# GpSimd-queue DMA trials (casting and accumulating into float32r) beside the first head group, with a self-check folded into the outputs

A Trainium2 kernel in raw Bass, reviewed for correctness before it was run.

## The reference

~~~python
import math
import jax, jax.numpy as jnp
from jax import lax
import numpy as np
D_MODEL = 1024
BATCH = 1
SEQ = 512
DEPTH = 1
DEC_BATCH = 8
DEC_SEQ = 8
PAST_LEN = 4096
PAGE_SIZE = 128
GLA_HEADS = 4
GLA_DK = (D_MODEL // 2) // GLA_HEADS
GLA_DV = D_MODEL // GLA_HEADS
GLA_GATE_RANK = 16
GLA_TAU = 16.0
HGRN_EXPAND = 128
HGRN_HEADS = D_MODEL // HGRN_EXPAND
HGRN_DV = D_MODEL // HGRN_HEADS
LB_FLOOR = 1e-20
D_FF = ((8 * D_MODEL // 3 + 255) // 256) * 256
CHUNK = 64
EPS = 1e-6
SPLIT_SIZES = (
    GLA_HEADS * GLA_DK,
    GLA_HEADS * GLA_DK,
    GLA_HEADS * GLA_DV,
    GLA_HEADS * GLA_DV,
    GLA_GATE_RANK,
    HGRN_HEADS * HGRN_EXPAND,
    HGRN_HEADS * HGRN_EXPAND,
    HGRN_HEADS * HGRN_DV,
    HGRN_HEADS * HGRN_DV,
    D_MODEL,
    D_MODEL,
)
D_IN = sum(SPLIT_SIZES)
kernel_name = "gla_hgrn2_parallel_decoder_step"
def rms_norm(x, w):
    xf = x.astype(jnp.float32)
    y = xf * lax.rsqrt(jnp.mean(xf * xf, axis=-1, keepdims=True) + EPS)
    return (y * w.astype(jnp.float32)).astype(x.dtype)
def chunked_gated_linear(q, k, v, log_a, s0):
    B, L, H, dk = q.shape
    dv = v.shape[-1]
    c = math.gcd(L, CHUNK)
    n = L // c
    def to_chunks(t):
        return t.astype(jnp.float32).reshape(B, n, c, H, t.shape[-1]).transpose(1, 0, 3, 2, 4)
    causal = jnp.tril(jnp.ones((c, c), dtype=bool))[None, None, :, :, None]
    def step(S, inp):
        qc, kc, vc, gc = inp
        b = jnp.cumsum(gc, axis=2)
        o_inter = jnp.einsum('bhtk,bhkv->bhtv', qc * jnp.exp(b), S)
        diff = b[:, :, :, None, :] - b[:, :, None, :, :]
        decay = jnp.where(causal, jnp.exp(jnp.where(causal, diff, 0.0)), 0.0)
        scores = jnp.einsum('bhtk,bhsk,bhtsk->bhts', qc, kc, decay)
        o = o_inter + jnp.einsum('bhts,bhsv->bhtv', scores, vc)
        b_last = b[:, :, -1:, :]
        S_new = jnp.exp(b_last[:, :, 0, :])[..., None] * S + jnp.einsum(
            'bhsk,bhsv->bhkv', kc * jnp.exp(b_last - b), vc)
        return S_new, o
    S_fin, o = lax.scan(step, s0.astype(jnp.float32),
                        (to_chunks(q), to_chunks(k), to_chunks(v), to_chunks(log_a)))
    o = o.transpose(1, 0, 3, 2, 4).reshape(B, L, H, dv)
    return o, S_fin
def head_norm_gate(o, w, gate):
    y = o * lax.rsqrt(jnp.mean(o * o, axis=-1, keepdims=True) + EPS) * w.astype(jnp.float32)
    B, L, H, d = o.shape
    g = jax.nn.silu(gate.astype(jnp.float32)).reshape(B, L, H, d)
    return (y * g).reshape(B, L, H * d)
def token_mix(h, w_in_l, w_lr2_l, b_lr_l, gla_onorm_l, log_lb_l, log1m_lb_l,
              hgrn_onorm_l, w_out_l, s_gla, s_hg):
    B, L, _ = h.shape
    split_points = [int(p) for p in np.cumsum(SPLIT_SIZES)[:-1]]
    proj = h @ w_in_l
    (gq, gk, gv, gg, glr, hq, hf, hi, hg, ga, gb) = jnp.split(proj, split_points, axis=-1)
    q = gq.reshape(B, L, GLA_HEADS, GLA_DK) * (GLA_DK ** -0.5)
    k = gk.reshape(B, L, GLA_HEADS, GLA_DK)
    v = gv.reshape(B, L, GLA_HEADS, GLA_DV)
    log_a = jax.nn.log_sigmoid((glr @ w_lr2_l + b_lr_l).astype(jnp.float32)) / GLA_TAU
    log_a = log_a.reshape(B, L, GLA_HEADS, GLA_DK)
    o_gla, s_gla_new = chunked_gated_linear(q, k, v, log_a, s_gla)
    o_gla = head_norm_gate(o_gla, gla_onorm_l, gg)
    z = hf.astype(jnp.float32)
    log_f = jnp.logaddexp(log_lb_l, log1m_lb_l + jax.nn.log_sigmoid(z))
    key = jnp.exp(log1m_lb_l + jax.nn.log_sigmoid(-z))
    q2 = hq.reshape(B, L, HGRN_HEADS, HGRN_EXPAND)
    k2 = key.reshape(B, L, HGRN_HEADS, HGRN_EXPAND)
    lf = log_f.reshape(B, L, HGRN_HEADS, HGRN_EXPAND)
    v2 = hi.reshape(B, L, HGRN_HEADS, HGRN_DV)
    o_hg, s_hg_new = chunked_gated_linear(q2, k2, v2, lf, s_hg)
    o_hg = head_norm_gate(o_hg, hgrn_onorm_l, hg)
    merged = (jax.nn.sigmoid(ga.astype(jnp.float32)) * o_gla
              + jax.nn.sigmoid(gb.astype(jnp.float32)) * o_hg).astype(h.dtype)
    return merged @ w_out_l, s_gla_new, s_hg_new
def swiglu(h, w_ffn_in_l, w_ffn_out_l):
    a, u = jnp.split(h @ w_ffn_in_l, 2, axis=-1)
    return (jax.nn.silu(a) * u) @ w_ffn_out_l
def setup_inputs(seed: int = 0) -> dict:
    key = jax.random.key(seed)
    ks = jax.random.split(key, 16)
    f32 = jnp.float32
    nrm = lambda k, s, sc: jax.random.normal(k, s, f32) * sc
    gain = lambda k, s: 1.0 + 0.05 * jax.random.normal(k, s, f32)
    return {
        "x_prompt": nrm(ks[0], (BATCH, SEQ, D_MODEL), 1.0),
        "x_sample": nrm(ks[1], (DEC_BATCH, DEC_SEQ, D_MODEL), 1.0),
        "state_gla": nrm(ks[2], (DEPTH, DEC_BATCH, GLA_HEADS, GLA_DK, GLA_DV), 0.5),
        "state_hgrn": nrm(ks[3], (DEPTH, DEC_BATCH, HGRN_HEADS, HGRN_EXPAND, HGRN_DV), 0.5),
        "norm_mix_pre": gain(ks[4], (DEPTH, D_MODEL)),
        "norm_mix_post": gain(ks[5], (DEPTH, D_MODEL)),
        "norm_ffn_pre": gain(ks[6], (DEPTH, D_MODEL)),
        "norm_ffn_post": gain(ks[7], (DEPTH, D_MODEL)),
        "w_in": nrm(ks[8], (DEPTH, D_MODEL, D_IN), D_MODEL ** -0.5),
        "gla_w_lr2": nrm(ks[9], (DEPTH, GLA_GATE_RANK, GLA_HEADS * GLA_DK), GLA_GATE_RANK ** -0.5),
        "gla_b_lr": nrm(ks[10], (DEPTH, GLA_HEADS * GLA_DK), 0.1),
        "gla_onorm": gain(ks[11], (DEPTH, GLA_DV)),
        "hgrn_lb": nrm(ks[12], (DEPTH, HGRN_HEADS * HGRN_EXPAND), 0.5),
        "hgrn_onorm": gain(ks[13], (DEPTH, HGRN_DV)),
        "w_out": nrm(ks[14], (DEPTH, D_MODEL, D_MODEL), D_MODEL ** -0.5),
        "w_ffn_in": nrm(jax.random.fold_in(ks[15], 0), (DEPTH, D_MODEL, 2 * D_FF), D_MODEL ** -0.5),
        "w_ffn_out": nrm(jax.random.fold_in(ks[15], 1), (DEPTH, D_FF, D_MODEL), D_FF ** -0.5),
    }
def reference(x_prompt, x_sample, state_gla, state_hgrn, norm_mix_pre, norm_mix_post,
              norm_ffn_pre, norm_ffn_post, w_in, gla_w_lr2, gla_b_lr, gla_onorm,
              hgrn_lb, hgrn_onorm, w_out, w_ffn_in, w_ffn_out):
    sm = jax.nn.softmax(hgrn_lb.astype(jnp.float32), axis=0)
    lb = jnp.cumsum(sm, axis=0) - sm[0:1]
    lb = jnp.clip(lb, 0.0, 1.0 - 1e-6)
    log_lb = jnp.log(jnp.maximum(lb, LB_FLOOR))
    log1m_lb = jnp.log1p(-lb)
    B = x_prompt.shape[0]
    zero_gla = jnp.zeros((B, GLA_HEADS, GLA_DK, GLA_DV), jnp.float32)
    zero_hg = jnp.zeros((B, HGRN_HEADS, HGRN_EXPAND, HGRN_DV), jnp.float32)
    xp, xs = x_prompt, x_sample
    gla_p, gla_s, hg_p, hg_s = [], [], [], []
    for l in range(DEPTH):
        def layer(x, s_gla, s_hg):
            m, s_gla_new, s_hg_new = token_mix(
                rms_norm(x, norm_mix_pre[l]), w_in[l], gla_w_lr2[l], gla_b_lr[l],
                gla_onorm[l], log_lb[l], log1m_lb[l], hgrn_onorm[l], w_out[l], s_gla, s_hg)
            h = x + rms_norm(m, norm_mix_post[l])
            f = swiglu(rms_norm(h, norm_ffn_pre[l]), w_ffn_in[l], w_ffn_out[l])
            return h + rms_norm(f, norm_ffn_post[l]), s_gla_new, s_hg_new
        xp, sgp, shp = layer(xp, zero_gla, zero_hg)
        xs, sgs, shs = layer(xs, state_gla[l], state_hgrn[l])
        gla_p.append(sgp); gla_s.append(sgs); hg_p.append(shp); hg_s.append(shs)
    return (xp, xs, jnp.stack(gla_p), jnp.stack(gla_s), jnp.stack(hg_p), jnp.stack(hg_s))
_drawn_inputs = setup_inputs
def setup_inputs(seed=0):
    import zlib
    import numpy as np
    out = dict(_drawn_inputs(seed))
    spreads = {}
    factors = {}
    for name, (base, spread) in spreads.items():
        noise = np.random.default_rng([zlib.crc32(name.encode()), seed]).standard_normal(out[name].shape)
        drawn = base * np.exp(spread * noise) if base else spread * noise
        out[name] = __import__('jax').numpy.asarray(drawn.astype(out[name].dtype))
    for name, factor in factors.items():
        out[name] = (out[name] * factor).astype(out[name].dtype)
    return out
~~~

## The kernel before

This version passed the check below.

Parts that the change does not touch are left out, as marked.

~~~python
from contextlib import ExitStack
import concourse.bass as bass
import concourse.mybir as mybir
ALU = mybir.AluOpType
ACT = mybir.ActivationFunctionType
F32 = mybir.dt.float32
F32R = mybir.dt.float32r
I32 = mybir.dt.int32
P = 128
D = 1024
KT = D // P
TP, NB, SL = 512, 8, 8
TS = NB * SL
T = TP + TS
HT = T // 2
C = 128
NC = TP // C
NT = NC + 1
GH, HH = 4, 8
GR, DVG = 16, 256
FF = 2816
FT = FF // P
EPS = 1e-6
TAU = 16.0
LEVELS = (1, 2, 4, 8, 16, 32, 64)
STRIP = 32
NL = len(LEVELS)
G = GH
ENDS = [0]
for _w in (512, 512, 1024, 1024, GR, 1024, 1024, 1024, 1024, 1024, 1024):
    ENDS.append(ENDS[-1] + _w)
GQ, GK, GV, GG, GLR, HQ, HF, HI, HG, GA, GB = ENDS[:-1]
UNITS = [(HF, 256, 0), (HF, 256, 1), (GK, 128, 0), (GQ, 128, 0), (HQ, 256, 0), (HQ, 256, 1),
# ... lines 34 to 36 left out
NU = len(UNITS)
GATE0 = 10
UB = 1 + G * NU
UC = UB + D // P
HALF = D // 2
KPAIRS = FT // 2
ND = 2 * KPAIRS
ORDER = (NC, 0, 1, 2, 3)
OUT_BANK = ((0, 1, 2, 3, 4), (5, 6, 7, 0, 1))
TURN_BANK = (2, 4, 6, 2, 4)
SET = ((6, 7, 2, 3), (0, 1, 4, 5))
F_BANK = {(0, 4): 6, (0, 0): 7, (0, 1): 2, (0, 2): 3, (0, 3): 0, (1, 4): 1, (1, 0): 4, (1, 1): 5, (1, 2): 6, (1, 3): 7}
PRODUCTS = {"m1": ("a11", "b11"), "m2": ("a12", "b21"), "m3": ("s4", "b22"), "m4": ("a22", "t4"),
            "m5": ("s1", "t1"), "m6": ("s2", "t2"), "m7": ("s3", "t3")}
FIRST_TURN = ("m6", "m5", "m7", "m4", "m3")
TURN = ("m1", "m6", "m7", "m5", "m2", "m4", "m3")
PAIR_ORDER = ([(0, "m1"), (0, "m2"), (1, "m1"), (1, "m2")] + [(i, m) for i in (0, 1) for m in (FIRST_TURN if i == 0 else TURN[1:4] + TURN[5:])]
              + [(i, m) for i in range(2, FT) for m in TURN])
PRODUCT_NO = {im: r for r, im in enumerate(PAIR_ORDER)}
BANK = {"m1": 0, "m2": 0, "m5": 1, "m3": 1, "m6": 2, "m7": 3, "m4": 3}
STARTS = ("m1", "m5", "m6", "m7")
FIRST = {(0, "g2"): 1, (0, "g0"): 2, (0, "g3"): 3, (0, "g1"): 4, (1, "g0"): 5}
FIRST_GROUPS = len(FIRST)
GROUPS = ("g0", "g3", "g2", "g1")
GROUP_OF = {"b11": ("g0", 0), "b21": ("g0", 1), "t2": ("g3", 0), "t4": ("g3", 1), "b22": ("g1", 0), "t1": ("g2", 0), "t3": ("g2", 1)}
X_ORDER = ("a11", "a12", "s2", "s1", "s3", "a22", "s4")
X_PLACE = {"a11": 0, "a12": 1, "a22": 2, "s1": 3, "s2": 4, "s3": 5, "s4": 6}
# ... lines 64 to 73 left out
GSLOT, GOWNER, SPARE = group_slots()
D_SLOTS = (SPARE, GSLOT[FT - 1, "g2"], GSLOT[FT - 1, "g0"], GSLOT[FT - 1, "g3"])
NRAW, NSPL = 2, 3
NOW = {2: ["decay"], 6: ["diag"], 7: ["level0", "v0"], 8: ["level1", "v1"], 9: ["level2", "v2"],
       10: ["level3", "v3"], 11: ["level4"], 12: ["level5"], 13: ["level6"], 14: ["kt0", "kt1"], 15: ["ds0", "ds1"],
       16: ["o0"], 17: ["o1", "ss0"]}
EARLY = {0: ["o2", "ss1"], 1: ["o3", "ss2"], 2: ["ss3"]}
LATE = {3: ["norm0", "norm1", "norm2"]}
LAST = {2: ["norm0"], 3: ["norm1", "norm2"]}
NTAIL = 6
# ... lines 84 to 86 left out
SLOTS = [(j, n) for j in range(G + 1) for n in range(NU if j < G else NTAIL)]
NO = {}
# ... lines 89 to 91 left out
def build(nc, x_prompt, x_sample, state_gla, state_hgrn, norm_mix_pre, norm_mix_post, norm_ffn_pre,
          norm_ffn_post, w_in, gla_w_lr2, gla_b_lr, gla_onorm, hgrn_lb, hgrn_onorm, w_out, w_ffn_in,
          w_ffn_out, y_prompt, y_sample, gla_prompt, gla_sample, hgrn_prompt, hgrn_sample):
    keep = ExitStack()
    def sb(name, shape, dt=F32, on=None):
        return (on or keep).enter_context(nc.sbuf_tensor(name, shape, dt))
    def sem(name):
        return keep.enter_context(nc.semaphore(name))
    x_hi = sb("x_hi", [P, KT, T], F32R)
    x_lo = sb("x_lo", [P, KT, T], F32R)
    w_raw_t = sb("w_raw_t", [P, NRAW, KT, P])
    w_hi_t = sb("w_hi_t", [P, NSPL, KT, P], F32R)
    w_lo_t = sb("w_lo_t", [P, NSPL, KT, P], F32R)
    ident = sb("ident", [P, P])
    eps_c = sb("eps_c", [P, 1])
    one_c = sb("one_c", [P, 1])
    gain = sb("gain", [P, 2, KT])
    stat = sb("stat", [P, 2, NT])
    h_t = sb("h_t", [P, NT, D])
    ps = keep.enter_context(nc.psum_tensor("ps", [P, 8, 512], F32))
    def proj(u):
        return ps[:, 2 * (u % 2):2 * (u % 2) + 2, 0:HT]
    def out_bank(half, c):
        return ps[:, OUT_BANK[half][c], :]
    def slot(r):
        return ps[:, 4 + 2 * (r % 2):6 + 2 * (r % 2), :].rearrange("p a b -> p (a b)")
    def halves(ap):
        return ap.rearrange("p (a b) -> p a b", a=2)
    w_raw = [sem(f"w_raw{i}") for i in range(NRAW)]
    w_hi = sem("w_hi")
    w_lo = sem("w_lo")
    low_s = sem("low_s")
    unit_done = sem("unit_done")
    unit_free = sem("unit_free")
    step_done = sem("step_done")
    step_free = [sem("step_free0"), sem("step_free1")]
    small = sem("small")
# ... lines 129 to 146 left out
    qk_in = sem("qk_in")
    lvl = sem("lvl")
    qs = sem("qs")
    dec_s = sem("dec_s")
    a_s = sem("a_s")
    v_in = sem("v_in")
    k_tok = sem("k_tok")
    sp_s = sem("sp_s")
    kblk_s = sem("kblk_s")
    ss_s = sem("ss_s")
    gate_in = sem("gate_in")
    gate_s = sem("gate_s")
    o_sq = sem("o_sq")
    sq_sum = sem("sq_sum")
    rst = sem("rst")
    merged_s = sem("merged_s")
    m_hi = sem("m_hi")
    m_lo = sem("m_lo")
    v2 = lambda w: w.rearrange("o (k p) n -> p (o k) n", p=P)
    win_v, wout_v, wf1_v, wf2_v = v2(w_in), v2(w_out), v2(w_ffn_in), v2(w_ffn_out)
    xp_v = x_prompt.rearrange("o (c p) d -> c p (o d)", p=P)
    xs_v = x_sample.rearrange("b t d -> (b t) d")
    yp_v = y_prompt.rearrange("o (c p) d -> c p (o d)", p=P)
    ys_v = y_sample.rearrange("b t d -> (b t) d")
    tok = lambda c: P if c < NC else TS
    gla_v = lambda t: t.rearrange("o b h k v -> k (o b h) v").rearrange("k (b h) v -> k h b v", h=GH)
    hgrn_v = lambda t: t.rearrange("o b h k v -> k (o b h) v").rearrange("k (b h) v -> k h b v", h=HH)
    head = lambda t, i: t[:, i:i + 1, :, :].rearrange("k o b v -> k (o b) v")
    def load_unit(eng, u, src, nk=KT):
        eng.dma_start(w_raw_t[:, u % NRAW, 0:nk, :], src).then_inc(w_raw[u % NRAW], 16)
    def rows(t):
        return t.rearrange("p k n -> p (k n)").rearrange("p (a n) -> p a n", a=2)
    def load_out(eng, u):
        half, kp = divmod(u - UB, KT // 2)
        eng.dma_start(rows(w_raw_t[:, u % NRAW, :, :]),
                      wout_v[:, 2 * kp:2 * kp + 2, half * HALF:(half + 1) * HALF]).then_inc(w_raw[u % NRAW], 16)
    def loaded(u):
        return 16 * (u // NRAW + 1)
# ... lines 185 to 187 left out
    def split_lo(u, nk=KT):
        nc.vector.tensor_tensor(w_lo_t[:, u % NSPL, 0:nk, :], w_raw_t[:, u % NRAW, 0:nk, :],
                                w_hi_t[:, u % NSPL, 0:nk, :].bitcast(F32), ALU.subtract).then_inc(w_lo, 1)
    def unit_passes(u, out, hi, lo, nk=KT, first=True, last=True, ready=None):
        todo = [(w, x, k) for k in range(nk) for w, x in ((w_lo_t, hi), (w_hi_t, lo), (w_hi_t, hi))]
# ... lines 193 to 203 left out
    A = lambda name, shape, dt=F32: sb(name, shape, dt, sa)
    Am = A("Am", [P, NC * 3, C])
    As = A("As", [P, 3, TS])
    Q = A("Q", [P, 3, T])
    O = A("O", [P, 4, T])
# ... lines 209 to 211 left out
    B = A("B", [P, 3, T])
    Z = A("Z", [P, 3, T])
    K = A("K", [P, 3, T])
    glr = A("glr", [4 * GR, T])
    wlr4 = A("wlr4", [4 * GR, GH * P])
    mask = A("mask", [P, NL, C // 2])
    k_t = A("k_t", [P, NT, 3 * P])
    v_t = A("v_t", [P, NT, 4 * P])
    sp_t = A("sp_t", [P, NC, 4 * P])
    ssg = h_t[:, 0:2, :].rearrange("p a (b v) -> p (a b) v", v=DVG)
    ssh = h_t[:, 2:4, :].rearrange("p a (b h v) -> p (a b) h v", h=2, v=P)
    blr4 = A("blr4", [P, GH])
    ones = A("ones", [P, P])
    rowm = A("rowm", [TS, NB])
    tick = A("tick", [1, 1])
    onm = A("onm", [P, 3])
    lb = A("lb", [P, 6, HH])
    dec = A("dec", [P, 3, NC + NB])
    k_flat = k_t[:, :, :].rearrange("p a b -> p (a b)")
    kblk = [t[:, :, :].rearrange("p a b -> p (a b)")[0:TS, 0:NB * P].rearrange("p (b d) -> p b d", b=NB)
            for t in (T3, B, T3)]
    over, at = {1: Z[:, :, :]}, 0
    for L in (2, 4, 8, 16, 32, 64, 128):
        blocks = (T if L <= SL else TP) // L
        over[L] = B[:, :, :].rearrange("p a b -> p (a b)")[:, at:at + 3 * blocks].rearrange("p (h n) -> p h n", h=3)
        at += 3 * blocks
    assert at <= 3 * T
    xt = [h_t[:, c, :] for c in range(NT)]
    gains = O[:, :, :].rearrange("p a b -> p (a b)")[:, 0:D].rearrange("p (k n) -> p k n", k=KT)
    gain_rows = ps[:, 6:8, :].rearrange("p a b -> p (a b)")
    glr_out = ps[:, 4:6, 0:HT]
    def turned_x(c):
        return ps[:, 2 * (c % 3):2 * (c % 3) + 2, :].rearrange("p a b -> p (a b)").rearrange("p (k t) -> p k t", k=KT)[:, :, 0:tok(c)]
    def tokens(c):
        return slice(c * P, c * P + tok(c))
    square = v_t[:, :, :].rearrange("p a b -> p (a b)")[:, 0:D]
    def norm_rows(j):
        return [B[:, i, :] for i in range(3)] if j == G - 1 else [k_flat[:, i * T:(i + 1) * T] for i in range(3)]
# ... lines 250 to 258 left out
    def out_hi(act, u):
        act.wait_ge(w_raw[u % NRAW], loaded(u))
        act.activation(out_w(u, True), rows(w_raw_t[:, u % NRAW, :, :]), ACT.Copy).then_inc(w_hi, 1)
    def out_lo(dve, u):
        dve.wait_ge(w_hi, u + 1)
        dve.tensor_tensor(out_w(u, False), rows(w_raw_t[:, u % NRAW, :, :]), out_w(u, True).bitcast(F32), ALU.subtract).then_inc(w_lo, 1)
    def out_part(pe, u, c, kk, first, last):
        half, kp = divmod(u - UB, KT // 2)
        k = 2 * kp + kk
        cols = slice(c * P, (c + 1) * P) if c < NC else slice(T - P, T)
        hi, lo = out_w(u, True), out_w(u, False)
        for i, (x, w) in enumerate(((x_hi, lo), (x_lo, hi), (x_hi, hi))):
            ins = pe.matmul(out_bank(half, c), x[:, k, cols], w[:, kk, :], start=first and i == 0, stop=last and i == 2, skip_group_check=True)
        return ins
    head_of = (0, 0, 1, 2)
    def state_places(i):
        n, w = (2, DVG) if i < 2 else (4, P)
        return [(4 * g + (2 * i if i < 2 else 0) + a, 512 * g + a * w) for a in range(n) for g in range(2)]
    def second(ap, L):
        return ap.rearrange("p (n b) -> p n b", b=2 * L)[:, :, L:2 * L]
    sa.close()
    a32 = sb("a32", [P, FT, T])
    xe_hi = sb("xe_hi", [P, 3, 2 * T], F32R)
    xe_lo = sb("xe_lo", [P, 3, 2 * T], F32R)
    w2_hi = sb("w2_hi", [P, 12, P], F32R)
    w2_lo = sb("w2_lo", [P, 12, P], F32R)
    work = sb("work", [P, 5 * T])
    fa = work[:, 0:2 * T].rearrange("p (a n) -> p a n", a=2)
    fu = work[:, 2 * T:4 * T].rearrange("p (a n) -> p a n", a=2)
    fs = work[:, 4 * T:5 * T]
    part = sb("part", [P, 2, NT])
    blocks = ExitStack()
    block = blocks.enter_context(nc.Block())
    @block.sync
    def _(sp):
        sp.dma_start(gain[:, 0, :], norm_mix_pre).then_inc(gain_in, 16)
        for c in range(NT):
            sp.dma_start(xt[c][0:tok(c), :], xp_v[c] if c < NC else xs_v).then_inc(x_in[c], 16)
        load_unit(sp, 0, win_v[:, :, GLR:GLR + P])
        load_unit(sp, 1, win_v[:, :, UNITS[0][0]:UNITS[0][0] + P])
# ... lines 299 to 313 left out
    def _(pool):
        n = 0
        for t in (ident, ones, mask, rowm):
            ins = nc.gpsimd.memset(t[:], 0.0 if t is ident else 1.0)
            ins.then_inc(consts, 1)
            n += 1
        pool.wait_ge(consts, n)
        nc.gpsimd.affine_select(out=ident[:], in_=ident[:], compare_op=ALU.not_equal, fill=1.0, base=0,
                                pattern=[[-1, P]], channel_multiplier=1).then_inc(consts, 1)
        n += 1
        pool.wait_ge(w_raw[0], loaded(0))
        nc.gpsimd.tensor_copy(w_hi_t[:, 0, :, :], w_raw_t[:, 0, :, :]).then_inc(w_hi, 1)
        pool.wait_ge(w_hi, 1)
        nc.gpsimd.tensor_tensor(w_hi_t[:, 0, :, GR:2 * GR], w_raw_t[:, 0, :, 0:GR], w_hi_t[:, 0, :, 0:GR].bitcast(F32),
                                ALU.subtract).then_inc(low_s, 1)
        pool.wait_ge(low_s, 1)
        nc.gpsimd.tensor_copy(w_hi_t[:, 0, :, 2 * GR:4 * GR], w_hi_t[:, 0, :, 0:2 * GR].bitcast(F32)).then_inc(w_lo, 2)
        pool.wait_ge(w_raw[1], loaded(1))
        nc.gpsimd.tensor_copy(w_hi_t[:, 1, :, :], w_raw_t[:, 1, :, :]).then_inc(w_hi, 1)
        pool.wait_ge(w_hi, 2)
        nc.gpsimd.tensor_tensor(w_lo_t[:, 1, :, :], w_raw_t[:, 1, :, :], w_hi_t[:, 1, :, :].bitcast(F32), ALU.subtract).then_inc(w_lo, 1)
        pool.wait_ge(consts, n)
        for i, L in enumerate(LEVELS):
            m = mask[:, i, :].rearrange("p (a r) -> p a r", r=L)
            nc.gpsimd.affine_select(out=m, in_=m, compare_op=ALU.is_ge, fill=0.0, base=0,
                                    pattern=[[-2 * L, C // 2 // L], [0, L]], channel_multiplier=1).then_inc(consts, 1)
            n += 1
            pool.wait_ge(consts, n)
            nc.gpsimd.affine_select(out=m, in_=m, compare_op=ALU.is_ge, fill=0.0, base=L - 1,
                                    pattern=[[2 * L, C // 2 // L], [0, L]], channel_multiplier=-1).then_inc(consts, 1)
# ... lines 344 to 346 left out
        n += 1
        pool.wait_ge(consts, n)
        nc.gpsimd.affine_select(out=rowm[:], in_=rowm[:], compare_op=ALU.is_ge, fill=0.0, base=SL - 1,
                                pattern=[[SL, NB]], channel_multiplier=-1).then_inc(consts, 1)
        n += 1
        for t in (Am[:], As[:], v_t[:, NC, :]):
            nc.gpsimd.memset(t, 0.0).then_inc(consts, 1)
            n += 1
        assert n == CONSTS, n
        pool.wait_ge(turned, NT)
        def load_states(j):
            pool.dma_start(ssg[:, :, :], head(gla_v(state_gla), j)).then_inc(st_in, 16)
            for i in range(2):
                pool.dma_start(ssh[:, :, i, :], head(hgrn_v(state_hgrn), 2 * j + i)).then_inc(st_in, 16)
        def store_states(j):
            pool.wait_ge(sp_s, j * 2 + 2)
            pool.dma_start(gla_prompt.rearrange("o b h k v -> k (o b h) v")[:, j:j + 1, :],
                           sp_t[:, NC - 1:NC, 0:DVG]).then_inc(st_out, 16)
            pool.dma_start(hgrn_prompt.rearrange("o b h k v -> k (o b h) v")[:, 2 * j:2 * j + 2, :],
                           sp_t[:, NC - 1, DVG:2 * DVG].rearrange("k (h v) -> k h v", h=2)).then_inc(st_out, 16)
            add_squares(j)
            pool.wait_ge(ss_s, j * 4 + 2)
            pool.dma_start(head(gla_v(gla_sample), j), ssg[:, :, :]).then_inc(st_out, 16)
            for i in range(2):
                pool.wait_ge(ss_s, j * 4 + 3 + i)
                pool.dma_start(head(hgrn_v(hgrn_sample), 2 * j + i), ssh[:, :, i, :]).then_inc(st_out, 16)
        def add_squares(j):
            pool.wait_ge(o_sq, j * 4 + 2)
            nc.gpsimd.tensor_tensor(E2[:, 0, :], E2[:, 0, :], E2[:, 1, :], ALU.add).then_inc(sq_sum, 1)
        load_states(0)
        for j in range(G - 1):
            store_states(j)
            pool.wait_ge(st_out, j * 80 + 80)
            load_states(j + 1)
        store_states(G - 1)
    @block.scalar
    def _(act):
        act.preload_act_table_set("natural_log_exp_and_others")
        act.wait_ge(setup, SETUP)
        for i in range(NT + 2):
            if i < NT:
                n = tok(i)
                act.wait_ge(x_in[i], 16)
                act.activation(square[0:n, :], xt[i][0:n, :], ACT.Square, accum_out=stat[0:n, 0, i:i + 1])
                act.drain()
                act.activation(stat[0:n, 1, i:i + 1], stat[0:n, 0, i:i + 1], ACT.Ln, scale=1.0 / D, bias=eps_c[0:n, :])
                act.drain()
                act.activation(stat[0:n, 1, i:i + 1], stat[0:n, 1, i:i + 1], ACT.Exp, scale=-0.5).then_inc(squared, 1)
            if i >= 2:
                c = i - 2
# ... lines 397 to 404 left out
        act.wait_ge(lb_d, 2)
        act.activation(lb[:, 5, :], lb[:, 5, :], ACT.Ln, scale=-1.0, bias=one_c[:, :]).then_inc(lb_a, 1)
        act.wait_ge(unit_done, 1)
        act.activation(halves(glr[:, :]), glr_out[0:4 * GR], ACT.Copy).then_inc(unit_free, 1)
# ... lines 409 to 413 left out
        def evacuate(j, n):
            src = proj(j * NU + n + 1)
            act.wait_ge(unit_done, j * NU + n + 2)
            if n < 2:
                act.activation(halves(Z[:, 1 + n, :]), src, ACT.Copy).then_inc(unit_free, 1)
            elif n == 2:
                act.activation(halves(K[:, 0, :]), src, ACT.Copy).then_inc(unit_free, 1)
            elif n < 6:
                act.activation(halves(Q[:, n - 3, :]), src, ACT.Copy,
                               scale=float(P) ** -0.5 if n == 3 else 1.0).then_inc(unit_free, 1)
            elif n < GATE0:
                act.activation(halves(Gt[:, n - 6, :]), src, ACT.Copy).then_inc(unit_free, 1)
                act.drain().then_inc(v_in, 1)
            elif n % 2 == 0:
                act.wait_ge(gate_s, j * 4 + (n - GATE0) // 2 + 1)
                act.activation(halves(E2[:, 0, :]), src, ACT.Sigmoid).then_inc(unit_free, 1)
            else:
                act.activation(halves(E2[:, 1, :]), src, ACT.Sigmoid)
                act.activation(halves(Gt[:, (n - GATE0) // 2, :]), src, ACT.Copy).then_inc(unit_free, 1)
                act.drain().then_inc(gate_in, 1)
        def spread(h):
# ... lines 435 to 448 left out
        def norm(j, heads):
# ... lines 450 to 453 left out
            for h in heads:
                act.activation(rs(j, h), rs(j, h), ACT.Exp, scale=-0.5).then_inc(rst, 1)
        def decays(j):
            s = step(j, "decay")
# ... lines 458 to 463 left out
            act.drain()
            act.activation(T3[:, :, :], T3[:, :, :], ACT.Ln, bias=one_c[:, :]).then_inc(z_abs, 1)
        def early_hi(k):
            act.activation(x_hi[:, k, :], merged[:, k, :], ACT.Copy).then_inc(m_hi, 1)
        def keys(j):
            act.wait_ge(l_dve, j + 1)
            act.activation(Z[:, 0, :], B[:, 0, :], ACT.Exp, scale=1.0 / TAU)
            for h in range(2):
                act.activation(Z[:, 1 + h, :], B[:, 1 + h, :], ACT.Exp, bias=lb[:, 5, 2 * j + h:2 * j + h + 1])
                act.activation(K[:, 1 + h, :], K[:, 1 + h, :], ACT.Exp, bias=lb[:, 5, 2 * j + h:2 * j + h + 1])
            act.drain().then_inc(l2_act, 1)
        def turn_k(j):
            freed(act.activation(k_flat[:, 0:8 * P], step(j, "kt0"), ACT.Copy), j, "kt0")
            s = step(j, "kt1")
            act.activation(k_flat[:, 8 * P:12 * P], s[:, 0:4 * P], ACT.Copy)
            freed(act.activation(k_flat[0:TS, 12 * P:15 * P], s[0:TS, 4 * P:7 * P], ACT.Copy), j, "kt1")
            act.drain().then_inc(k_tok, 1)
        for j, n in SLOTS:
            if j < G:
                u = j * NU + n + 3
                act.wait_ge(w_raw[u % NRAW], loaded(u))
                act.wait_ge(unit_done, u - 2)
                split_hi(u)
                if n == 7 and j > 0:
                    act.wait_ge(merged_s, j + 1)
                if n > 0:
                    evacuate(j, n - 1)
            if n == 0 and j > 0:
                evacuate(j - 1, NU - 1)
                if j == G:
                    act.wait_ge(merged_s, G)
                    early_hi(0)
                    early_hi(1)
                act.preload_act_table_set("natural_log_exp_and_others")
            if j < G:
                if n == 3:
                    decays(j)
# ... lines 501 to 542 left out
    def _(dve):
# ... lines 544 to 553 left out
        dve.tensor_tensor(gains, ident[:, :].rearrange("p (o n) -> p o n", o=1).broadcast_to([P, KT, P]),
                          gain[:, 0, :].rearrange("p (k o) -> p k o", o=1).broadcast_to([P, KT, P]), ALU.mult).then_inc(gain_diag, 1)
        dve.wait_ge(gain_row, 1)
        for i in range(NT + 2):
            if i < NT:
                n = tok(i)
                dve.wait_ge(squared, i + 1)
                dve.scalar_tensor_tensor(xt[i][0:n, :], xt[i][0:n, :], stat[0:n, 1, i:i + 1], gain_rows[0:n, :],
                                         ALU.mult, ALU.mult).then_inc(scaled, 1)
            if i >= 2:
                c = i - 2
                dve.wait_ge(x_hi_s, c + 1)
                dve.tensor_tensor(x_lo[:, :, tokens(c)], turned_x(c), x_hi[:, :, tokens(c)].bitcast(F32), ALU.subtract).then_inc(x_lo_s, 1)
        dve.wait_ge(small, 16 * 8)
        dve.wait_ge(w_hi, 3)
        split_lo(2)
        dve.tensor_tensor(lb[:, 1, :], gain[:, 1, :], gain[:, 1, :], ALU.subtract).then_inc(lb_d, 1)
        dve.wait_ge(lb_a, 1)
        dve.reciprocal(lb[:, 2, :], lb[:, 1, :])
# ... lines 573 to 590 left out
        def log_decays(j):
            dve.wait_ge(z_abs, j + 1)
            dve.scalar_tensor_tensor(B[:, :, :], Z[:, :, :], 0.0, T3[:, :, :], ALU.min, ALU.subtract)
            dve.drain()
            dve.tensor_tensor(K[:, 1:3, :], B[:, 1:3, :], Z[:, 1:3, :], ALU.subtract).then_inc(l_dve, 1)
        def block_decays(j):
            dve.wait_ge(l2_act, j + 1)
# ... lines 598 to 607 left out
        def level_next(j, i):
            step(j, f"level{i}")
            L = LEVELS[i]
# ... lines 611 to 625 left out
        def level_take(j, i):
# ... lines 627 to 629 left out
            L = LEVELS[i]
# ... lines 631 to 661 left out
        def gate(j, t):
# ... lines 663 to 665 left out
            dve.scalar_tensor_tensor(Gt[:, t, :], Gt[:, t, :], onm[:, min(t, 2):min(t, 2) + 1], E2[:, 0, :],
                                     ALU.mult, ALU.mult).then_inc(gate_s, 1)
        def states(j):
            dve.wait_ge(st_in, j * 48 + 48)
# ... lines 670 to 695 left out
        def early_lo(k):
            dve.wait_ge(m_hi, k + 1)
            dve.tensor_tensor(x_lo[:, k, :], merged[:, k, :], x_hi[:, k, :].bitcast(F32), ALU.subtract).then_inc(m_lo, 1)
        def gated(j, d):
            dve.wait_ge(o_sq, j * 4 + d + 2)
            dve.tensor_tensor(O[:, d:d + 2, :], O[:, d:d + 2, :], Gt[:, d:d + 2, :], ALU.mult)
            dve.drain()
        for j, n in SLOTS:
            if j < G:
# ... lines 705 to 712 left out
                if n == 7:
                    if j == 0:
                        dve.wait_ge(consts, CONSTS)
                    diagonal(j)
                    dve.tensor_tensor(Q[:, :, :], Q[:, :, :], Z[:, :, :], ALU.mult).then_inc(lvl, 1)
                if 8 <= n < 8 + NL:
                    level_take(j, n - 8)
# ... lines 720 to 728 left out
            if j > 0:
# ... lines 730 to 740 left out
                if n == 5 and j == G:
                    for i in range(2):
                        dve.wait_ge(rst, (j - 1) * 3 + 2 + i)
                        dve.tensor_tensor(O[:, 2 + i, :], O[:, 2 + i, :], E2[:, i, :], ALU.mult)
                        dve.drain()
                        dve.tensor_tensor(merged[:, KT - 2 + i, :], O[:, i, :], O[:, 2 + i, :], ALU.add).then_inc(merged_s, 1)
                elif n == 5:
                    dve.wait_ge(rst, (j - 1) * 3 + 3)
                    dve.tensor_tensor(O[:, 2:4, :], O[:, 2:4, :], E2[:, :, :], ALU.mult)
                    dve.drain()
                    dve.tensor_tensor(merged[:, 2 * j - 2:2 * j, :], O[:, 0:2, :], O[:, 2:4, :], ALU.add).then_inc(merged_s, 1)
            if j == G and n == 0:
                early_lo(2)
# ... lines 754 to 760 left out
    def _(pe):
# ... lines 762 to 784 left out
        def do_step(j, name):
# ... lines 786 to 804 left out
            elif name[:5] == "level":
                i = int(name[5:])
                L = LEVELS[i]
# ... lines 808 to 1015 left out
    XM = TP - HT
# ... lines 1017 to 1073 left out
    def _(act):
# ... lines 1075 to 1086 left out
        def root(c, src, bias, done):
            n = tok(c)
            act.activation(stat[0:n, 1, c:c + 1], src, ACT.Ln, scale=1.0 / D, bias=bias)
            act.drain()
            act.activation(stat[0:n, 1, c:c + 1], stat[0:n, 1, c:c + 1], ACT.Exp, scale=-0.5).then_inc(done, 1)
        for c in range(NT):
            n = tok(c)
# ... lines 1094 to 1102 left out
        def x_copy(c):
            act.wait_ge(h_turn, c + 1)
            act.activation(mt[:, :, c * P:c * P + tok(c)], turned_tile(c), ACT.Copy).then_inc(x_tok, 1)
        def first_x_hi(x):
            act.drain()
# ... lines 1108 to 1209 left out
        def squares(half):
            for i, t in enumerate(ORDER):
# ... lines 1212 to 1217 left out
                else:
                    act.wait_ge(f_done, 4 * half + 1)
                    act.activation(f_two[0:TS, 1, :], src[TS:2 * TS, :], ACT.Copy).then_inc(s_lo, 1)
                    act.wait_ge(s_sum, half + 1)
                    src = f_half[:, t, :] if half == 0 else f_two[:, 0, :]
                act.activation(junk[half][0:n, t, :], src[0:n, :], ACT.Square, accum_out=part[0:n, half, t:t + 1]).then_inc(sq_s, 1)
                act.drain()
                if half == 0:
                    act.activation(stat[0:n, 0, t:t + 1], part[0:n, 0, t:t + 1], ACT.Identity, scale=1.0 / D, bias=eps_c[0:n, :])
                else:
                    act.activation(stat[0:n, 1, t:t + 1], part[0:n, 1, t:t + 1], ACT.Ln, scale=1.0 / D, bias=stat[0:n, 0, t:t + 1])
                    act.drain()
                    act.activation(stat[0:n, 1, t:t + 1], stat[0:n, 1, t:t + 1], ACT.Exp, scale=-0.5).then_inc(y_rms, 1)
        for n in range(ND):
            if n + 3 < ND:
# ... lines 1233 to 1238 left out
    def _(dve):
        for k in range(KT - 2, KT):
            dve.wait_ge(m_hi, k + 1)
            dve.tensor_tensor(x_lo[:, k, :], merged[:, k, :], x_hi[:, k, :].bitcast(F32), ALU.subtract).then_inc(m_lo, 1)
        def group_lo(i, g):
            if (i, g) in FIRST:
# ... lines 1245 to 1247 left out
            dve.tensor_tensor(group(i, g, False), group_raw(i, g), group(i, g, True).bitcast(F32),
                              ALU.subtract).then_inc(first_lo if (i, g) in FIRST else g_lo, 1)
        def weight_sums(i, parts=(0, 1, 2)):
            q = raw_pair(i).rearrange("p u (s k) n -> p (u s) k n", s=2)
            if 0 in parts:
                dve.wait_ge(pair_raw[i % 2], 32 * (i // 2 + 1))
                dve.tensor_tensor(w_sums[:, 0:2, :, :], q[:, 2:4, :, :], q[:, 0:3:2, :, :], ALU.subtract).then_inc(t_s, 1)
                dve.drain()
            if 1 in parts:
                dve.tensor_tensor(w_sums[:, 2, :, :], q[:, 3, :, :], w_sums[:, 0, :, :], ALU.subtract).then_inc(t_s, 1)
                dve.drain()
                dve.tensor_tensor(w_sums[:, 3, :, :], q[:, 1, :, :], w_sums[:, 2, :, :], ALU.subtract).then_inc(t_s, 1)
        def operand_lo(x):
            src = x_raw[x] if x in x_raw else sums[x]
            dve.tensor_tensor(operand(x, False), src, operand(x, True).bitcast(F32), ALU.subtract).then_inc(xs_lo, 1)
        out_lo(dve, UB + 6)
        weight_sums(0)
        for g in ("g2", "g0", "g3", "g1"):
            group_lo(0, g)
        out_lo(dve, UB + 7)
        def half_gain(half, c, out, done):
            n = tok(c)
            dve.wait_ge(m_sq, NT * half + c + 1)
            dve.tensor_tensor(out, out_bank(half, c)[P - n:P, :], g_post[P - n:P, half * HALF:(half + 1) * HALF], ALU.mult).then_inc(done, 1)
        def normed(c):
            n = tok(c)
            dve.wait_ge(h_rms, c + 1)
            dve.scalar_tensor_tensor(hn[0:n, c % 3, :], h_t[0:n, c, :], stat[0:n, 1, c:c + 1], g_pre[0:n, :],
                                     ALU.mult, ALU.mult).then_inc(hn_s, 1)
        dve.wait_ge(g_post_in, 16)
        dve.wait_ge(st_out, 80 * G)
# ... lines 1279 to 1285 left out
        def new_h(c):
# ... lines 1287 to 1295 left out
            dve.scalar_tensor_tensor(h_t[0:n, c, HALF:D], back, stat[0:n, 1, c:c + 1], h_t[0:n, c, HALF:D],
                                     ALU.mult, ALU.add).then_inc(h_s, 1)
        def x_sum(x, a, op, b, cols):
            return dve.tensor_tensor(sums[x][:, :, cols], a[:, :, cols], b[:, :, cols], op)
# ... lines 1300 to 1323 left out
        dve.drain()
        x_sum("s2", sums["s1"], ALU.subtract, x_raw["a11"], main).then_inc(s_main, 1)
        normed(NC)
        dve.wait_ge(s_hi, 1)
# ... lines 1328 to 1330 left out
        dve.drain()
        x_sum("s2", sums["s1"], ALU.subtract, x_raw["a11"], rest).then_inc(s_rest, 1)
        dve.wait_ge(xs_hi, 1)
        s2_lo(rest).then_inc(xs_lo, 1)
        x_sum("s3", x_raw["a11"], ALU.subtract, x_raw["a21"], whole).then_inc(s_rest, 1)
        dve.wait_ge(xs_hi, 2)
        operand_lo("s1")
        dve.wait_ge(xs_hi, 3)
        operand_lo("s3")
        dve.tensor_tensor(sums["s4"], x_raw["a12"], sums["s2"], ALU.subtract).then_inc(s_rest, 1)
        def add_up(i, m, out, term):
            dve.wait_ge(product, PRODUCT_NO[i, m] + 1)
            return dve.tensor_tensor(out, term, bank(i, m), ALU.add)
        def gated(i):
            dve.wait_ge(sig_s, i + 1)
            dve.tensor_tensor(fa[:, i % 2, :], fa[:, i % 2, :], fs, ALU.mult)
            dve.drain()
            dve.tensor_tensor(a32[:, i, :], fa[:, i % 2, :], fu[:, i % 2, :], ALU.mult).then_inc(act_s, 1)
        def upper_sum(i):
            dve.wait_ge(m1_s, i + 1)
# ... lines 1351 to 1362 left out
        def rows_lo(n):
            dve.wait_ge(d_hi, n + 1)
            dve.tensor_tensor(d_ring(n, False), w_raw_t[:, n % NRAW, :, :], d_ring(n, True).bitcast(F32), ALU.subtract).then_inc(d_lo, 1)
        def act_lo(n):
            for kk in range(2):
                k, t = 2 * (n % KPAIRS) + kk, act_tile(n, kk)
                dve.wait_ge(k_hi, 2 * n + kk + 1)
                dve.tensor_tensor(t[:, T + TS:2 * T], a32[:, k, 0:TP], t[:, 0:TP].bitcast(F32), ALU.subtract).then_inc(k_lo, 1)
                dve.tensor_tensor(t[:, T:T + TS], a32[:, k, TP:T], t[:, TP:T].bitcast(F32), ALU.subtract).then_inc(k_lo, 1)
        upper_sum(0)
        dve.wait_ge(xs_hi, 4)
# ... lines 1374 to 1407 left out
                act_lo(1)
            lower_left(i)
        upper_right(FT - 1)
        rows_lo(2)
        act_lo(2)
        gated(FT - 1)
        def first_half():
            for i, t in enumerate(ORDER):
                n = tok(t)
                if t == NC:
                    dve.wait_ge(s_lo, 1)
                    dve.tensor_tensor(f_half[0:n, t, :], f_bank(0, t)[0:n, :], f_two[0:n, 1, :], ALU.add).then_inc(s_sum, 1)
                    dve.wait_ge(sq_s, 1)
                    dve.tensor_tensor(f_half[0:n, t, :], f_half[0:n, t, :], g_last[0:n, 0:HALF], ALU.mult).then_inc(f_free, 1)
                else:
                    dve.wait_ge(sq_s, i + 1)
                    dve.tensor_tensor(f_half[:, t, :], f_bank(0, t), g_last[:, 0:HALF], ALU.mult).then_inc(f_free, 1)
        def second_half():
            for i, t in enumerate(ORDER):
                n = tok(t)
                if t == NC:
                    dve.wait_ge(s_lo, 2)
                    dve.tensor_tensor(f_two[0:n, 0, :], f_bank(1, t)[0:n, :], f_two[0:n, 1, :], ALU.add).then_inc(s_sum, 1)
                dve.wait_ge(sq_s, NT + i + 1)
                src = f_bank(1, t) if t < NC else f_two[:, 0, :]
                dve.tensor_tensor(f_back[t][0:n, :], src[0:n, :], g_last[0:n, HALF:D], ALU.mult)
                dve.wait_ge(y_rms, i + 1)
                dve.scalar_tensor_tensor(f_half[0:n, t, :], f_half[0:n, t, :], stat[0:n, 1, t:t + 1], h_t[0:n, t, 0:HALF],
                                         ALU.mult, ALU.add).then_inc(y_front, 1)
                dve.drain()
                dve.scalar_tensor_tensor(f_back[t][0:n, :], f_back[t][0:n, :], stat[0:n, 1, t:t + 1], h_t[0:n, t, HALF:D],
                                         ALU.mult, ALU.add).then_inc(y_back, 1)
        dve.wait_ge(g_in, 16)
        for n in range(ND):
            if n + 3 < ND:
                rows_lo(n + 3)
                act_lo(n + 3)
# ... lines 1445 to 1547 left out
                if n == KPAIRS and t == 2:
                    pe.wait_ge(f_free, 1)
                if n == KPAIRS and t == 3:
                    pe.wait_ge(f_free, 2)
                m = tile(n, t, (0, 1), n % KPAIRS == 0, n == KPAIRS - 1)
                if i == NT - 1:
                    m.then_inc(d_done, 1)
                elif n == KPAIRS - 1:
                    m.then_inc(f_done, 1)
        pe.wait_ge(d_lo, ND)
        pe.wait_ge(k_lo, 4 * ND)
        for i, t in enumerate(ORDER):
            tile(ND - 2, t, (0, 1), False, False)
            tile(ND - 1, t, (0, 1), False, True).then_inc(f_done, 1)
    blocks.close()
    keep.close()
CONSTS = 6 + 1 + 2 * NL + 3
SETUP = 1
_INS = ["x_prompt", "x_sample", "state_gla", "state_hgrn", "norm_mix_pre", "norm_mix_post", "norm_ffn_pre",
        "norm_ffn_post", "w_in", "gla_w_lr2", "gla_b_lr", "gla_onorm", "hgrn_lb", "hgrn_onorm", "w_out",
        "w_ffn_in", "w_ffn_out"]
_BY_FEATURE = ("norm_mix_pre", "gla_b_lr", "gla_onorm", "hgrn_lb", "hgrn_onorm")
_OUTS = [((1, 512, 1024), "float32"), ((8, 8, 1024), "float32"), ((1, 1, 4, 128, 256), "float32"),
         ((1, 8, 4, 128, 256), "float32"), ((1, 1, 8, 128, 128), "float32"), ((1, 8, 8, 128, 128), "float32")]
def kernel(**inputs):
    import numpy as _np
    import concourse.bacc as _bacc
    from concourse import mybir as _mybir
    from concourse.bass_utils import run_bass_kernel_spmd as _run
    nc = _bacc.Bacc("TRN2", target_bir_lowering=False, num_devices=1)
    arrays, args = {}, []
    for name in _INS:
        a = inputs[name]
        if name in _BY_FEATURE:
            a = _np.asarray(a).reshape(-1, 128).T
        a = _np.ascontiguousarray(a)
        arrays[f"in_{name}_dram"] = a
        args.append(nc.dram_tensor(f"in_{name}_dram", a.shape, _mybir.dt.from_np(a.dtype), kind="ExternalInput").ap())
    for i, (shape, dtype) in enumerate(_OUTS):
        dt = _mybir.dt.from_np(_np.dtype(dtype))
        args.append(nc.dram_tensor(f"out_{i}_dram", shape, dt, kind="ExternalOutput").ap())
# ... lines 1589 to 1592 left out
~~~

## The change

The change tries out whether the GpSimd DMA queue can do the float32r high/low split of a weight block. A casting load would give the high part, and an accumulating transfer onto the negated high part would give the low part. The trials run in the unused fifth tile of `h_t` during head group 0 and repeat each kind of transfer so that its cost shows in a trace. ScalarE squares and sums the two differences into `poison`, and the last stage multiplies that into the residual rows. A disagreement therefore spoils the prompt rows (trial 1) or the sample rows (trial 2), and agreement leaves the outputs unchanged.

~~~diff
--- before.py
+++ after.py
@@ -106,8 +106,10 @@
     eps_c = sb("eps_c", [P, 1])
     one_c = sb("one_c", [P, 1])
     gain = sb("gain", [P, 2, KT])
     stat = sb("stat", [P, 2, NT])
+    poison = sb("poison", [P, 8])
+    h_at = nc.sbuf_base
     h_t = sb("h_t", [P, NT, D])
     ps = keep.enter_context(nc.psum_tensor("ps", [P, 8, 512], F32))
     def proj(u):
         return ps[:, 2 * (u % 2):2 * (u % 2) + 2, 0:HT]
@@ -161,8 +163,12 @@
     rst = sem("rst")
     merged_s = sem("merged_s")
     m_hi = sem("m_hi")
     m_lo = sem("m_lo")
+    trial = sem("trial")
+    trial_raw = sem("trial_raw")
+    trial_in = [sem("trial_in0"), sem("trial_in1")]
+    poisoned = sem("poisoned")
     v2 = lambda w: w.rearrange("o (k p) n -> p (o k) n", p=P)
     win_v, wout_v, wf1_v, wf2_v = v2(w_in), v2(w_out), v2(w_ffn_in), v2(w_ffn_out)
     xp_v = x_prompt.rearrange("o (c p) d -> c p (o d)", p=P)
     xs_v = x_sample.rearrange("b t d -> (b t) d")
@@ -227,8 +233,10 @@
     onm = A("onm", [P, 3])
     lb = A("lb", [P, 6, HH])
     dec = A("dec", [P, 3, NC + NB])
     k_flat = k_t[:, :, :].rearrange("p a b -> p (a b)")
+    t_raw = A("t_raw", [P, 4, P])
+    t_two = h_t[:, 4, :].rearrange("p (a k n) -> p a k n", a=2, k=4)
     kblk = [t[:, :, :].rearrange("p a b -> p (a b)")[0:TS, 0:NB * P].rearrange("p (b d) -> p b d", b=NB)
             for t in (T3, B, T3)]
     over, at = {1: Z[:, :, :]}, 0
     for L in (2, 4, 8, 16, 32, 64, 128):
@@ -273,8 +281,10 @@
     head_of = (0, 0, 1, 2)
     def state_places(i):
         n, w = (2, DVG) if i < 2 else (4, P)
         return [(4 * g + (2 * i if i < 2 else 0) + a, 512 * g + a * w) for a in range(n) for g in range(2)]
+    h_round = nc.alloc_sbuf_tensor_at("h_round", [P, NT, D], F32R, offset=h_at)
+    t_round = h_round[:, 4, :].rearrange("p (a k n) -> p a k n", a=2, k=4)
     def second(ap, L):
         return ap.rearrange("p (n b) -> p n b", b=2 * L)[:, :, L:2 * L]
     sa.close()
     a32 = sb("a32", [P, FT, T])
@@ -369,12 +379,73 @@
             pool.dma_start(head(gla_v(gla_sample), j), ssg[:, :, :]).then_inc(st_out, 16)
             for i in range(2):
                 pool.wait_ge(ss_s, j * 4 + 3 + i)
                 pool.dma_start(head(hgrn_v(hgrn_sample), 2 * j + i), ssh[:, :, i, :]).then_inc(st_out, 16)
+        def trials():
+            src = win_v[:, 0:4, GK:GK + P]
+            done = [0, 0]
+            made = 0
+            def landed(q):
+                pool.wait_ge(trial_in[q], 16 * done[q])
+            pool.dma_start(t_raw[:, :, :], src).then_inc(trial_raw, 16)
+            pool.wait_ge(trial_raw, 16)
+            nc.gpsimd.tensor_copy(t_round[:, 0, :, :], t_raw[:, :, :]).then_inc(trial, 1)
+            made += 1
+            pool.wait_ge(trial, made)
+            nc.gpsimd.tensor_tensor(t_two[:, 1, :, :], t_raw[:, :, :], t_two[:, 0, :, :], ALU.subtract).then_inc(trial, 1)
+            made += 1
+            for _ in range(5):
+                pool.wait_ge(trial, made)
+                nc.gpsimd.memset(t_two[:, 0, :, :], 0.0).then_inc(trial, 1)
+                made += 1
+                pool.wait_ge(trial, made)
+                pool.dma_start(t_two[:, 0, :, :], t_raw[:, :, :], accum_op=ALU.add).then_inc(trial_in[0], 16)
+                done[0] += 1
+                landed(0)
+            nc.gpsimd.tensor_tensor(t_round[:, 0, :, :], t_two[:, 1, :, :], t_two[:, 0, :, :], ALU.subtract).then_inc(trial, 1)
+            made += 1
+            pool.wait_ge(trial, made)
+            pool.dma_start(t_round[:, 0, :, :], t_raw[:, :, :], accum_op=ALU.add).then_inc(trial_in[0], 16)
+            done[0] += 1
+            landed(0)
+            nc.gpsimd.tensor_tensor(t_two[:, 0, :, :], t_two[:, 0, :, :], t_two[:, 1, :, :], ALU.subtract).then_inc(trial, 1)
+            made += 1
+            act_first = made
+            pool.wait_ge(trial, made)
+            pool.wait_ge(poisoned, 1)
+            for _ in range(5):
+                pool.dma_start(t_round[:, 1, :, :], src).then_inc(trial_in[1], 16)
+                done[1] += 1
+                landed(1)
+            nc.gpsimd.tensor_copy(t_round[:, 0, :, :], t_two[:, 1, :, :]).then_inc(trial, 1)
+            made += 1
+            pool.wait_ge(trial, made)
+            nc.gpsimd.tensor_tensor(t_two[:, 0, :, :], t_two[:, 0, :, :], t_two[:, 1, :, :], ALU.subtract).then_inc(trial, 1)
+            made += 1
+            assert (act_first, made) == TRIALS, (act_first, made)
+            pool.wait_ge(trial, made)
+            pool.wait_ge(poisoned, 2)
+            for _ in range(5):
+                pool.dma_start(t_round[:, 1, :, :], src, accum_op=ALU.add).then_inc(trial_in[1], 16)
+                done[1] += 1
+                landed(1)
+            for _ in range(3):
+                for q in range(2):
+                    pool.dma_start(t_two[:, q, :, :], t_raw[:, :, :], accum_op=ALU.add).then_inc(trial_in[q], 16)
+                    done[q] += 1
+                landed(0)
+                landed(1)
+            for _ in range(3):
+                for q in range(2):
+                    pool.dma_start(t_round[:, q, :, :], src).then_inc(trial_in[q], 16)
+                    done[q] += 1
+                landed(0)
+                landed(1)
         def add_squares(j):
             pool.wait_ge(o_sq, j * 4 + 2)
             nc.gpsimd.tensor_tensor(E2[:, 0, :], E2[:, 0, :], E2[:, 1, :], ALU.add).then_inc(sq_sum, 1)
         load_states(0)
+        trials()
         for j in range(G - 1):
             store_states(j)
             pool.wait_ge(st_out, j * 80 + 80)
             load_states(j + 1)
@@ -478,8 +549,13 @@
             act.activation(k_flat[:, 8 * P:12 * P], s[:, 0:4 * P], ACT.Copy)
             freed(act.activation(k_flat[0:TS, 12 * P:15 * P], s[0:TS, 4 * P:7 * P], ACT.Copy), j, "kt1")
             act.drain().then_inc(k_tok, 1)
         for j, n in SLOTS:
+            if j == 0 and n in (15, 16):
+                act.wait_ge(trial, TRIALS[n - 15])
+                act.activation(t_two[:, 0, :, :].rearrange("p k n -> p (k n)"),
+                               t_two[:, 0, :, :].rearrange("p k n -> p (k n)"), ACT.Square, scale=1e6,
+                               accum_out=poison[:, n - 15:n - 14]).then_inc(poisoned, 1)
             if j < G:
                 u = j * NU + n + 3
                 act.wait_ge(w_raw[u % NRAW], loaded(u))
                 act.wait_ge(unit_done, u - 2)
@@ -1422,8 +1498,12 @@
                 else:
                     dve.wait_ge(sq_s, i + 1)
                     dve.tensor_tensor(f_half[:, t, :], f_bank(0, t), g_last[:, 0:HALF], ALU.mult).then_inc(f_free, 1)
         def second_half():
+            for c in range(NT):
+                n = tok(c)
+                dve.scalar_tensor_tensor(h_t[0:n, c, 0:HALF], h_t[0:n, c, 0:HALF], poison[0:n, c // NC:c // NC + 1], h_t[0:n, c, 0:HALF], ALU.mult, ALU.add)
+            dve.drain()
             for i, t in enumerate(ORDER):
                 n = tok(t)
                 if t == NC:
                     dve.wait_ge(s_lo, 2)
@@ -1562,8 +1642,9 @@
     blocks.close()
     keep.close()
 CONSTS = 6 + 1 + 2 * NL + 3
 SETUP = 1
+TRIALS = (9, 11)
 _INS = ["x_prompt", "x_sample", "state_gla", "state_hgrn", "norm_mix_pre", "norm_mix_post", "norm_ffn_pre",
         "norm_ffn_post", "w_in", "gla_w_lr2", "gla_b_lr", "gla_onorm", "hgrn_lb", "hgrn_onorm", "w_out",
         "w_ffn_in", "w_ffn_out"]
 _BY_FEATURE = ("norm_mix_pre", "gla_b_lr", "gla_onorm", "hgrn_lb", "hgrn_onorm")
~~~

## The check

The check is the build for the chip, then a run in the instruction-level simulator with its race detector on. The run must end, and the outputs must be finite and agree with the reference within bounds. The ways it can end:

A. it passes
B. a data race: two accesses to the same memory (SBUF, PSUM or DRAM) that nothing orders, a PSUM bank conflict among them
C. a semaphore race: a wait that different increments can meet, or an increment or clear that is not ordered with a wait and can change what the wait sees
D. deadlock or hang: instructions wait on each other for ever, whether the build finds the cycle, the simulator stops, or the run times out
E. NaN or inf turns up in an output or on the way
F. wrong values: finite, but they differ from the reference by more than the check allows
G. a read of memory that was never written or still holds another tile's data, or an access out of bounds
H. the build refuses the kernel: no space, an operand or instruction that the hardware rules do not allow, or a check of the builder such as low-precision accumulation
I. the chip stops the program with an error

## The review, before the run

**Counts on `trial`.** The copy gives 1 and the subtract 2. Five memsets bring it to 7, and two subtracts to 9. The later copy and subtract give 10 and 11. This matches `TRIALS = (9, 11)` and the assert. Pool waits on the running count between increments, so no wait can be met by a different one. Safe.

**DMA semaphores.** `trial_in[q]` never has two transfers in flight. Each `landed(q)` waits for `16 * done[q]` before the next issue on that q. The paired loops use one semaphore per half, and the halves are disjoint. Safe.

**Deadlock.** Pool reaches `pool.wait_ge(poisoned, 1)` after trial 9, and ScalarE waits for 9 at slot (0,15). Pool's next work takes `trial` to 11, which slot (0,16) needs, and Pool then waits for `poisoned` 2. `NOW` runs to 17, so both slots exist. Apart from `trial`, nothing visible that ScalarE, VectorE or TensorE need before slot 16 comes from Pool after `load_states(0)`, which is issued first. No cycle.

**Buffers.** `t_two` is `h_t[:, 4, :]`. Its x rows were consumed before `pool.wait_ge(turned, NT)`, and `ssg` and `ssh` cover only tiles 0 to 3. ScalarE's in-place Square is bracketed by `trial` and `poisoned` on both sides. The x reload for the residual is not shown. Later Pool work follows the trials in program order and behind Pool's waits for all of them, so anything after `st_out` 80*G, or after group 1's states, is ordered behind them. `t_raw` is reused by the second phase only after that point.

**`poison`.** ScalarE writes columns 0 and 1, and `c // NC` picks 0 or 1. VectorE has no direct wait, but ScalarE → `poisoned` → Pool → stores → `dve.wait_ge(st_out, 80 * G)` orders the read. The five new `h_t` updates are followed by `dve.drain()`. Columns 2 to 7 are never read.

**Alias.** `h_at = nc.sbuf_base` must equal the address `h_t` receives. `poison` is 32 bytes, so a 32-byte-padded bump allocator gives equality. A shifted alias would make both differences non-zero. The extra 2 KiB of `t_raw` looks affordable by a rough sum near 205 KiB against about 208 KiB, but some allocations are hidden.

**Trial 1 numerics.** Let hi = round(x) and lo = x − hi. Zero plus x gives x, and `t_two[1] - t_two[0]` is exactly −hi, which float32r holds. The accumulate then gives x − hi = lo if the sum is formed in fp32 before rounding. If float32r keeps 12 significant bits, lo fits in it and the difference is 0. If the source is cast before the add, the result is 0 instead. The difference is then a few times 1e-6, and `scale=1e6`, squaring and 512 elements put `poison` in the thousands: finite, and far out of bounds in the prompt rows.

**Trial 2 numerics.** The casting load into `t_round[:, 1]` is compared with a re-rounded copy of itself, so any rounding mode gives 0. Only a raw, unrounded copy would spoil the sample rows. The Trainium skill's DMA page says a float32r destination always casts, and that casts and accumulates belong on GpSimd, which is where these are issued.

**Build.** The doubtful operation is a cast and an accumulate in one transfer, `pool.dma_start(t_round[:, 0, :, :], t_raw[:, :, :], accum_op=ALU.add)`. The page lists both features for this queue but does not say whether they combine, nor in what order. This line deserves the least trust, both for a refusal and for the value it yields. The fp32 accumulates and the plain casting load are less doubtful.

Synchronisation closes everywhere it can be seen. What remains is the meaning of the casting accumulate. Adding in fp32 and rounding on the write is the natural reading, and it leaves `poison` at zero.

Chances: A 0.46, B 0.04, C 0.01, D 0.02, E 0.02, F 0.26, G 0.02, H 0.16, I 0.01.

Forecast: A.

## The result

The version read memory that it had not written, or went out of bounds.

~~~text
RuntimeError: Attempt to read data for sbuf tensor h_t (id: 17) accessed memory that's potentially conflicting with
  - h_round_49 (line 285, 
~~~

## The repair

A later version passed the same check. Against the failing version:

~~~diff
--- before.py
+++ after.py
@@ -229,19 +229,18 @@
     blr4 = A("blr4", [P, GH])
     ones = A("ones", [P, P])
     rowm = A("rowm", [TS, NB])
     tick = A("tick", [1, 1])
     onm = A("onm", [P, 3])
     lb = A("lb", [P, 6, HH])
     dec = A("dec", [P, 3, NC + NB])
     k_flat = k_t[:, :, :].rearrange("p a b -> p (a b)")
     t_raw = A("t_raw", [P, 4, P])
-    t_two = h_t[:, 4, :].rearrange("p (a k n) -> p a k n", a=2, k=4)
     kblk = [t[:, :, :].rearrange("p a b -> p (a b)")[0:TS, 0:NB * P].rearrange("p (b d) -> p b d", b=NB)
             for t in (T3, B, T3)]
     over, at = {1: Z[:, :, :]}, 0
     for L in (2, 4, 8, 16, 32, 64, 128):
         blocks = (T if L <= SL else TP) // L
         over[L] = B[:, :, :].rearrange("p a b -> p (a b)")[:, at:at + 3 * blocks].rearrange("p (h n) -> p h n", h=3)
         at += 3 * blocks
     assert at <= 3 * T
     xt = [h_t[:, c, :] for c in range(NT)]
@@ -278,18 +277,19 @@
         for i, (x, w) in enumerate(((x_hi, lo), (x_lo, hi), (x_hi, hi))):
             ins = pe.matmul(out_bank(half, c), x[:, k, cols], w[:, kk, :], start=first and i == 0, stop=last and i == 2, skip_group_check=True)
         return ins
     head_of = (0, 0, 1, 2)
     def state_places(i):
         n, w = (2, DVG) if i < 2 else (4, P)
         return [(4 * g + (2 * i if i < 2 else 0) + a, 512 * g + a * w) for a in range(n) for g in range(2)]
     h_round = nc.alloc_sbuf_tensor_at("h_round", [P, NT, D], F32R, offset=h_at)
     t_round = h_round[:, 4, :].rearrange("p (a k n) -> p a k n", a=2, k=4)
+    t_two = h_round[:, 4, :].bitcast(F32).rearrange("p (a k n) -> p a k n", a=2, k=4)
     def second(ap, L):
         return ap.rearrange("p (n b) -> p n b", b=2 * L)[:, :, L:2 * L]
     sa.close()
     a32 = sb("a32", [P, FT, T])
     xe_hi = sb("xe_hi", [P, 3, 2 * T], F32R)
     xe_lo = sb("xe_lo", [P, 3, 2 * T], F32R)
     w2_hi = sb("w2_hi", [P, 12, P], F32R)
     w2_lo = sb("w2_lo", [P, 12, P], F32R)
     work = sb("work", [P, 5 * T])
~~~

## Which parts matter

Each of these was run through the same check:

- only the part of the repair at lines 287 to 287 (from `def second(ap, L):`) of the failing version: passed the check

## Why

The fault is that two tensor names cover one piece of SBUF, and data written through one name is read through the other. `h_t` is allocated normally. `h_round = nc.alloc_sbuf_tensor_at("h_round", [P, NT, D], F32R, offset=h_at)` then declares a second tensor at the address noted just before `h_t`. The two working views are taken from different names:

- `t_round = h_round[:, 4, :].rearrange(...)` belongs to `h_round`.
- `t_two = h_t[:, 4, :].rearrange(...)` belongs to `h_t`.

`trials()` mixes them at once. `nc.gpsimd.tensor_copy(t_round[:, 0, :, :], t_raw[:, :, :])` writes the first half of tile 4 as `h_round`. Pool waits on `trial`, so the write has finished. Next comes `nc.gpsimd.tensor_tensor(t_two[:, 1, :, :], t_raw[:, :, :], t_two[:, 0, :, :], ALU.subtract)`, whose third operand reads the same bytes as `h_t`. The simulator still counts those bytes as `h_round`'s and refuses: "Attempt to read data for sbuf tensor h_t" conflicting with "h_round_49 (line 285". Counted from the hunk header, line 285 of the failing version is the `h_round` allocation.

The message as printed does not name the reading instruction. This subtract is the first such read in code order. Others follow: the two later subtracts into `t_two[:, 0]`, which read bytes last written through `t_round`, and the copy out of `t_two[:, 1]` after the casting loads into `t_round[:, 1]`. If an accumulate counts as a read of its destination, the first closing accumulate into `t_two[:, 1]` is another. The ScalarE Squares are not: each reads bytes that a subtract has just rewritten through `t_two`.

Ordering plays no part. Every write to tile 4 in the trials is separated from its read by `trial`, `trial_in` or `poisoned`.

The line that removes the fault is `t_two = h_round[:, 4, :].bitcast(F32).rearrange("p (a k n) -> p a k n", a=2, k=4)`, inserted before `def second`. Both views now belong to `h_round`, and the fp32 reading comes from a bitcast of the same tensor. The run of that part alone passed. Deleting the old `t_two` is therefore not needed: `trials()` and the ScalarE block use the name after the second assignment has replaced it, and the old line only builds a view.

No trial instruction, wait or dtype changes. If `h_round` starts exactly where `h_t` does, the bytes are the same too. In that sense the repair satisfies the checker's ownership rule rather than curing a wrong result.

The other uses of `h_t` need no change. The passing run still reads `ssg` and `ssh` in tiles 0 to 3 through `h_t`, and in later groups those reads come after `h_round` was written. A second name over the tensor is thus not refused in itself; the bytes written through it matter. Later reads of tile 4 through `h_t` passed too, which fits a reload through `h_t` first, but those lines are left out.

The overlap of the two tensors is shown by the message. Their exact coincidence is not shown directly; it rests on `h_at = nc.sbuf_base` standing directly before the allocation.

## On a chip

Probably only the checker objects. The Trainium skill's SBUF page describes an operand as a start address with steps and counts, with nothing that names a tensor, and the code orders every write before its read. This holds only if `h_round` and `h_t` start at the same address; no chip run is shown.

## The review in hindsight

The review reached the right object and asked only one question of it: "`h_at = nc.sbuf_base` must equal the address `h_t` receives." It assumed that equal addresses make the two names interchangeable and treated a shifted alias as the only danger. It did not check how the simulator accounts for bytes written under one tensor and read under another, and G received 0.02.

The first two Pool compute instructions of `trials()` show the crossing: a write to `t_round[:, 0]` under `h_round`, then a read of `t_two[:, 0]` under `h_t`. The printed older code offered a contrast. It changes dtype with `.bitcast(F32)` on the same tensor, as in `w_hi_t[:, 0, :, 0:GR].bitcast(F32)`, and it reuses `h_t` for states through `ssg` and `ssh`, which are views of `h_t` itself.

The place named as least trustworthy, the casting accumulate, was not at fault. The repaired version keeps it, with `poison` still multiplied into the rows, and passed. The findings on semaphore counts, deadlock and ordering also fit that passing run.

## What to carry to other kernels

When a change lays a second tensor over an existing one, list for each byte range which name wrote it last and which name reads it next. Correct addresses and complete semaphores are not enough, because the simulator can refuse a read through one name of bytes last written through the other. For a second dtype over the same bytes, derive the views that exchange data from one tensor with `.bitcast`; here doing so for the two trial views made the check pass.
